# A change to a kernel

A Trainium2 kernel in raw Bass. Each change is traced through the code before it is run; then its result is given, and at the end why.

## The inputs

From the reference program:

~~~python
D_MODEL = 1024
BATCH = 1
SEQ = 1024
DEPTH = 2
CTX_LEN = 256
GRID_W = 64
Q_BLOCK = 128
ROPE_BASE = 10000.0
EPS = 1e-6
GQA_HEADS = 8
GQA_KV_HEADS = 2
GQA_HEAD_DIM = 64
MLA_HEADS = 8
MLA_Q_RANK = 256
MLA_KV_RANK = 128
MLA_NOPE_DIM = 64
MLA_ROPE_DIM = 32
MLA_V_DIM = 64
ATTN_WIDTH = GQA_HEADS * GQA_HEAD_DIM + MLA_HEADS * MLA_V_DIM
ATTN_SPLITS = (GQA_HEADS * GQA_HEAD_DIM, GQA_KV_HEADS * GQA_HEAD_DIM, GQA_KV_HEADS * GQA_HEAD_DIM,
               MLA_Q_RANK, MLA_KV_RANK, MLA_ROPE_DIM, ATTN_WIDTH)
ATTN_IN = (GQA_HEADS + 2 * GQA_KV_HEADS) * GQA_HEAD_DIM + MLA_Q_RANK + MLA_KV_RANK + MLA_ROPE_DIM + ATTN_WIDTH
HY_WIDTH = D_MODEL
HY_ORDER = 2
HY_SHORT = 3
HY_BANDS = 16
HY_EMB = 1 + 2 * HY_BANDS
HY_FFN = 64
HY_FAST_DECAY = 0.3
HY_SLOW_DECAY = 1.5
HY_DECAY_TARGET = 1e-2
CONV_CH = D_MODEL // 2
CONV_WIDTH = 31
SB_HEADS = 8
SB_HEAD_DIM = 64
SB_WIDTH = SB_HEADS * SB_HEAD_DIM
EV_IN = 2 * CONV_CH + 3 * SB_WIDTH
EV_OUT_IN = CONV_CH + SB_WIDTH
def setup_inputs(seed=0):
    out = dict(first_inputs(seed))
    for name, value in second_inputs(seed + 1).items():
        if name != "x":
            out[name + "_2"] = value
    return out
def setup_inputs(seed=0):
    import zlib
    import numpy as np
    out = dict(_drawn_inputs(seed))
    spreads = {}
    factors = {'attn_q_norm': 5.718,
     'attn_k_norm': 7.489,
     'mla_q_norm': 6.615,
     'hy_conv_b': 17.534,
     'hy_freq': 4.135,
     'ev_dw_b_2': 3.386,
     'ev_ln_b_2': 4.556,
     'ev_q_g_2': 3.668,
     'ev_k_g_2': 5.114,
     'od_rg_b_2': 25.375,
     'od_ig_b_2': 8.0,
     'hy_ffn_b2': 3.209}
    for name, (base, spread) in spreads.items():
        noise = np.random.default_rng([zlib.crc32(name.encode()), seed]).standard_normal(out[name].shape)
        drawn = base * np.exp(spread * noise) if base else spread * noise
        out[name] = __import__('jax').numpy.asarray(drawn.astype(out[name].dtype))
    for name, factor in factors.items():
        out[name] = (out[name] * factor).astype(out[name].dtype)
    return out
~~~

## The kernel

This version passes the check below. Parts that the changes do not touch are left out, as marked.

~~~python
from contextlib import ExitStack
import math
import numpy as np
import concourse.bass as bass
from concourse import mybir
F32 = mybir.dt.float32
I32 = mybir.dt.int32
ALU = mybir.AluOpType
ACT = mybir.ActivationFunctionType
AX = mybir.AxisListType
P = 128
D = 1024
# ... lines 13 to 29 left out
KEYS = CTX + L
# ... lines 31 to 270 left out
def attention_project(nc, tag, d, ident, src, n_tiles, key0, vec, with_queries, early, queries):
# ... lines 272 to 288 left out
    with ExitStack() as ctx:
# ... lines 290 to 350 left out
        with nc.Block() as block:
# ... lines 352 to 431 left out
            def _(act):
# ... lines 433 to 479 left out
                def heads_part(n, s, c):
                    for part in after_chunk[c]:
                        if part == "expand":
                            expand(n, s)
                        elif part != "low" and part % 2:
# ... lines 485 to 615 left out
            def _(pe):
# ... lines 617 to 627 left out
                    if c == 0:
                        pe.wait_ge(hT_act, signals(t + 1))
                        pe.wait_ge(hT_dve, signals(t + 1))
                    a, b = chunks[c]
                    pe.wait_ge(w_chunk_in[c], signals(16))
                    pe.wait_ge(copied, signals(t * NCH + (c + 1)))
                    for kt in range(KT):
                        mm = nc.tensor.matmul(acc[:, (s * NCH + c) % 2, 0:b - a], hT[:, s, kt, :], weights(kt, a, b),
                                              start=(kt == 0), stop=(kt == KT - 1))
                    mm.then_inc(projected, 1)
                def turn_low(n, s):
                    t = n * S + s
                    pe.wait_ge(low_ready, signals(t + 1))
                    pe.wait_ge(h_emptied[0], signals(t * (NG // 2)))
                    for j in range(3):
                        last = nc.tensor.transpose(hturn[:, 0, j, :], low[:, j * P:(j + 1) * P], ident[:, :])
                    last.then_inc(h_turned, 1)
                def expand(n, s):
                    t = n * S + s
                    pe.wait_ge(h_emptied[0], signals(t * (NG // 2) + 1))
                    pe.wait_ge(prepared, signals(2))
                    pe.wait_ge(early.ukv_in, signals(16))
                    if with_queries:
                        pe.wait_ge(queries.uq_in, signals(16))
                    for u, (kind, a, b) in enumerate(ups):
                        pe.wait_ge(up_copied, signals(t * NU + (u + 1)))
                        if kind == "q":
                            for kt in range(MQR // P):
                                mm = nc.tensor.matmul(up[:, u % 2, 0:b - a], lowT[:, kt, :], w_uq[:, kt, a:b],
                                                      start=(kt == 0), stop=(kt == MQR // P - 1))
                        else:
                            mm = nc.tensor.matmul(up[:, u % 2, 0:b - a], lowT[:, 2, :], w_ukv[:, a:b], start=True, stop=True)
                        mm.then_inc(expanded, 1)
                def turn_heads(n, s, g):
                    t = n * S + s
                    if g == 1:
                        pe.wait_ge(heads_ready, signals(t + (S + 1)))
                    pe.wait_ge(h_emptied[g % 2], signals(t * (NG // 2) + g // 2))
                    for j, h in enumerate(groups[g - 1]):
                        last = nc.tensor.transpose(hturn[0:QD, g % 2, j, :], heads[:, h, :], ident[:, :])
                    last.then_inc(h_turned, 1)
                def heads_part(n, s, c):
                    for part in after_chunk[c]:
                        if part == "low":
                            turn_low(n, s)
                        elif part == "expand":
                            expand(n, s)
                        else:
                            turn_heads(n, s, part)
                def step(n, s, prev, next):
                    for c in range(NCH):
                        project(n, s, c)
                        if prev and c in after_chunk:
                            heads_part(*before(n, s), c)
                        if next and c == NCH - 2:
                            turn_tokens(*after(n, s))
                def finish(n, s):
                    for c in after_chunk:
                        heads_part(n, s, c)
                pe.wait_ge(cols_in, signals(16 * 3))
                nc.tensor.transpose(up[:, 0, 0:3 * KT], col_rows[:, :], ident[0:3 * KT, 0:3 * KT]).then_inc(cols_turned, 1)
                pe.wait_ge(heads_in, signals(16 * 4))
                pe.wait_ge(consts, signals(7))
                nc.tensor.matmul(up[:, 1, :], one[:, :], w_row[:, :], start=True, stop=True).then_inc(rows_spread, 1)
                pe.sem_inc(copied, 2)
                pe.sem_inc(up_copied, 2)
                schedule(pe, turn_tokens, step, finish)
def stage_attention_project(nc, d, ident, early):
    with ExitStack() as ctx:
        queries = Queries(nc, ctx)
        attention_project(nc, "ctx", d, ident, d["ctx"][0], CTX // P, 0, 1, False, early, queries)
        attention_project(nc, "lat", d, ident, d["x"][0], L // P, CTX, 0, True, early, queries)
def stage_attention(nc, d, ident, ahead, rooms):
    SB = VB
    KB = KEYS // SB
    GROUPS_Q = P // SB
    PAIR = 2 * TT
    SET = 4
    SETS = PAIR // SET
    SEGMENTS = [(0, 0, 0, 1), (2, 0, 0, 1), (4, 1, 0, 2), (GQ, GKV, 1, 4)]
# ... lines 708 to 714 stand in the diff
    BANKS = [(0, 1, 2), (3, 0, 1), (2, 3, 0), (1, 2, 3)]
    PV_BANK = 4
    BACK_AT = 7 * NC + NC // 2
    with ExitStack() as ctx:
        sb, pb, sem, begin = tools(nc, ctx, "att")
        qT, kT = sb("qT", [P, 2, L]), sb("kT", [P, 2, KEYS])
        v = sb("v", [P, 2, KB, HD])
        part_max, nmax = sb("part_max", [P, 2, NCH]), sb("nmax", [P, 2])
        total, both, inv = sb("total", [P, PAIR, NCH]), sb("both", [P, SET]), sb("inv", [P, SET])
        oT, stack = sb("oT", [P, SET, GROUPS_Q, SB]), sb("stack", [P, HD])
        o = sb("o", [P, 2, TT, HD])
        acc = pb("acc", [P, 8 * NC])
        def probsT(part):
            return rooms[part % 2][:, 0:SET * KEYS].rearrange("p (t k) -> p t k", k=KEYS)
        def probs(j):
            at = SET * KEYS + j % 2 * KEYS
            return rooms[j // 2 % 2][:, at:at + KEYS]
        def scores(j, c):
            at = BANKS[j % SET][c] * NC
            return acc[:, at:at + CHUNKS[c].stop - CHUNKS[c].start]
        head_in, v_in = ([sem(f"{n}{s}") for s in range(2)] for n in ("head_in", "v_in"))
        scored, expd = ([sem(f"{n}{c}") for c in range(NCH)] for n in ("scored", "expd"))
        part_maxed, maxed, turned, stacked = (sem(n) for n in ("part_maxed", "maxed", "turned", "stacked"))
        weighted, oT_low, oT_high, backed, added, inverted, o_done = (
            sem(n) for n in ("weighted", "oT_low", "oT_high", "backed", "added", "inverted", "o_done"))
        o_free = [sem(f"o_free{s}") for s in range(2)]
        stored = [sem(f"stored{s}", software=True) for s in range(2)]
        begin(ahead[1])
        with nc.Block() as block:
            @block.sync
            def _(sp):
                def body(n, i, seg):
                    h0, k0, kstep, _ = seg
                    first = isinstance(n, int) and n == 0
                    for s in range(2):
                        kv = bass.ds(i * 2 + (k0 + s), 1) if kstep else slice(k0, k0 + 1)
                        head = bass.ds(i * 2 + (h0 + s), 1)
                        if not first:
                            sp.wait_ge(scored[NCH - 1], signals(n * PAIR - PAIR + (s + 1) * TT))
                        if kstep:
                            for e in (slice(0, HD), slice(HD, QD)):
                                sp.dma_start(qT[e, s, :], d["QT"][head, e, :].rearrange("a e t -> (a e) t")).then_inc(head_in[s], 16)
                                sp.dma_start(kT[e, s, :], d["KT"][kv, e, :].rearrange("a e t -> (a e) t")).then_inc(head_in[s], 16)
                        else:
                            for half, keys in enumerate((slice(0, KEYS), CHUNKS[NCH - 1])):
                                e = slice(half * HD, (half + 1) * HD)
                                sp.dma_start(qT[e, s, :], d["QT"][head, 0:HD, :].rearrange("a e t -> (a e) t"))\
                                    .then_inc(head_in[s], 16)
                                sp.dma_start(kT[e, s, keys], d["KT"][kv, 0:HD, keys].rearrange("a e t -> (a e) t"))\
                                    .then_inc(head_in[s], 16)
                        if not first:
                            sp.wait_ge(weighted, signals(n * (SETS * NL) - SETS * NL + (s + 1) * (SETS // 2) * NL))
                        for a in range(GROUPS_Q):
                            sp.dma_start(v[a * SB:(a + 1) * SB, s, :, :], d["V"][kv, :, :, :].rearrange("a i b e -> (a i) b e"))\
                                .then_inc(v_in[s], 16)
                n0 = 0
                for seg in SEGMENTS:
                    if seg[3] == 1:
                        body(n0, 0, seg)
                    else:
                        with sp.Fori(0, seg[3]) as i:
                            body(i + n0, i, seg)
                    n0 += seg[3]
                ahead[0](sp)
            @block.gpsimd
            def _(pool):
                def body(n, i, seg):
                    for s in range(2):
                        pool.wait_ge(o_done, signals(n * SETS + (s + 1) * (SETS // 2)))
                        cols = bass.ds(i * (2 * HD) + (seg[0] + s) * HD, HD)
                        pool.dma_start(d["o0"][:, cols].rearrange("(t p) e -> p t e", p=P), o[:, s, :, :])\
                            .then_inc(stored[s], 16)
                    for s in range(2):
                        pool.wait_ge(stored[s], n * 16 + 16)
                        pool.sem_inc(o_free[s], 1)
                with pool.Fori(0, NPAIRS) as n:
                    body(n, n, (0, 0, 0, 0))
            def at_tile(n, j):
                return (n, j) if j < PAIR else (n + 1, j - PAIR)
            def set_before(n, k):
                return (n, k - 1) if k else (n - 1, SETS - 1)
            @block.scalar
            def _(act):
                def exp(n, j):
                    act.wait_ge(maxed, signals(n * PAIR + (j + 1)))
                    if not (isinstance(n, int) and n == 0 and j < SET):
                        act.wait_ge(turned, signals(n * PAIR + (j - SET + 1)))
# ... lines 802 to 804 left out
                def take(n, k):
                    act.wait_ge(weighted, signals(n * (SETS * NL) + (k + 1) * NL))
                    for half, out in enumerate((oT_low, oT_high)):
                        at = (PV_BANK + 2 * half) * NC
                        nc.scalar.activation(oT[:, :, 2 * half:2 * half + 2, :].rearrange("p t a j -> p a t j"),
                                             acc[:, at:at + 2 * NC].rearrange("p (a x) -> p a x", a=2)[:, :, 0:SET * SB]
                                             .rearrange("p a (t j) -> p a t j", j=SB), ACT.Copy).then_inc(out, 1)
                def body(n, first, last):
                    for j in range(PAIR):
                        k, u = divmod(j, SET)
                        if u == SET - 1 and not (first and k == 0):
# ... lines 816 to 825 left out
            def _(dve):
# ... lines 827 to 834 left out
                def turn(n, j):
                    dve.wait_ge(expd[NCH - 1], signals(n * PAIR + (j + 1)))
                    k = j // SET
                    if not (isinstance(n, int) and n == 0 and k < 2):
                        dve.wait_ge(weighted, signals(n * (SETS * NL) + (k - 1) * NL))
                    nc.vector.transpose(probsT(k)[:, j % SET, :], probs(j)).then_inc(turned, 1)
                def add_totals(n, k):
                    dve.wait_ge(inverted, signals(n * SETS + k))
                    nc.vector.tensor_reduce(both[:, :], total[:, k * SET:(k + 1) * SET, :], AX.X, ALU.add).then_inc(added, 1)
# ... lines 844 to 847 left out
                def normalise(n, k):
# ... lines 849 to 853 left out
                    nc.vector.tensor_tensor(o[:, s, k % 2 * SET:(k % 2 + 1) * SET, :],
                                            acc[:, BACK_AT:BACK_AT + SET * HD].rearrange("p (t e) -> p t e", e=HD),
                                            inv[:, :].unsqueeze(2).to_broadcast([P, SET, HD]), ALU.mult).then_inc(o_done, 1)
                def body(n, first, last):
                    for j in range(PAIR):
                        k, u = divmod(j, SET)
                        closing = u == SET - 1 and not (first and k == 0)
                        if j + 1 < PAIR or not last:
                            part_maximum(*at_tile(n, j + 1), 1)
                            part_maximum(*at_tile(n, j + 1), 2)
                            maximum(*at_tile(n, j + 1))
                        if closing:
                            add_totals(*set_before(n, k))
                        turn(n, j)
                        if closing:
                            invert(*set_before(n, k))
                        if j + 2 < PAIR or not last:
                            part_maximum(*at_tile(n, j + 2), 0)
                        if closing:
                            normalise(*set_before(n, k))
                nc.vector.tensor_tensor(stack[:, :], ident[:, 0:HD], ident[:, HD:], ALU.add).then_inc(stacked, 1)
                for c in range(NCH):
                    part_maximum(0, 0, c)
                maximum(0, 0)
                part_maximum(0, 1, 0)
                body(0, True, False)
                with dve.Fori(1, NPAIRS - 1) as n:
                    body(n, False, False)
                body(NPAIRS - 1, False, True)
                add_totals(NPAIRS - 1, SETS - 1)
                invert(NPAIRS - 1, SETS - 1)
                normalise(NPAIRS - 1, SETS - 1)
            @block.tensor
            def _(pe):
                def score(n, j, c, here, following):
                    shared = here if j < PAIR else following
                    n, j = at_tile(n, j)
                    s, t = j // TT, j % TT
                    cols = slice(t * P, (t + 1) * P)
                    at = n * PAIR + j if isinstance(n, int) else None
                    if t == 0 and c == 0:
                        pe.wait_ge(head_in[s], signals(n * (16 * QK_LOADS) + 16 * QK_LOADS))
                    if c == 0 and (at is None or at > 1):
                        pe.wait_ge(expd[NCH - 1], signals(n * PAIR + (j - 1)))
                    if c and (at is None or at > 0):
                        pe.wait_ge(expd[c - 1], signals(n * PAIR + j))
                    e = slice(0, QD) if not shared else slice(HD, 2 * HD) if c == NCH - 1 else slice(0, HD)
                    nc.tensor.matmul(scores(j, c), qT[e, s, cols], kT[e, s, CHUNKS[c]], start=True, stop=True).then_inc(scored[c], 1)
                def weigh(n, k, lump):
                    s = k // 2
                    if lump == 0:
                        if k % 2 == 0:
                            pe.wait_ge(v_in[s], signals(n * (16 * V_LOADS) + 16 * V_LOADS))
                        pe.wait_ge(turned, signals(n * PAIR + (k + 1) * SET))
                        if not (isinstance(n, int) and n == 0 and k == 0):
                            pe.wait_ge(o_done, signals(n * SETS + k))
                    for b in range(*LUMPS[lump]):
                        e = slice(b % 2 * HD, (b % 2 + 1) * HD)
                        for a in range(GROUPS_Q):
                            rows = slice(a * SB, (a + 1) * SB)
                            at = (PV_BANK + a) * NC
                            mm = nc.tensor.matmul(acc[e, at:at + SET * SB].rearrange("p (t j) -> p t j", j=SB),
                                                  v[rows, s, b, :], probsT(k)[rows, :, b * SB:(b + 1) * SB],
                                                  start=(b < 2), stop=(b >= KB - 2))
                    mm.then_inc(weighted, 1)
                def back(n, k):
                    pe.wait_ge(oT_low, signals(n * SETS + (k + 1)))
                    pe.wait_ge(oT_high, signals(n * SETS + (k + 1)))
                    for t in range(SET):
                        mm = nc.tensor.matmul(acc[:, BACK_AT + t * HD:BACK_AT + (t + 1) * HD],
                                              oT[:, t, :, :].rearrange("p a j -> p (a j)"), stack[:, :], start=True, stop=True)
                    mm.then_inc(backed, 1)
                def body(n, here, following):
                    first = isinstance(n, int) and n == 0
                    for j in range(PAIR):
                        k, u = divmod(j, SET)
                        if j + 1 < PAIR or following is not None:
                            score(n, j + 1, 1, here, following)
                            score(n, j + 1, 2, here, following)
                        if j + 2 < PAIR or following is not None:
                            score(n, j + 2, 0, here, following)
                        if first and k == 0:
                            continue
                        if u < NL:
                            weigh(*set_before(n, k), u)
                        else:
                            back(*set_before(n, k))
                pe.wait_ge(stacked, signals(1))
                for c in range(NCH):
                    score(0, 0, c, True, None)
                score(0, 1, 0, True, None)
                body(0, True, True)
                with pe.Fori(1, SHARED - 1) as n:
                    body(n, True, True)
                body(SHARED - 1, True, False)
                with pe.Fori(SHARED, NPAIRS - 1) as n:
                    body(n, False, False)
                body(NPAIRS - 1, False, None)
                for lump in range(NL):
                    weigh(NPAIRS - 1, SETS - 1, lump)
                back(NPAIRS - 1, SETS - 1)
def rows_of(n, s, slots=2):
    return bass.ds(n * (slots * P) + s * P, P)
def two_halves(eng, n_tiles, front, back):
    front(0, 0)
    with eng.Fori(0, n_tiles // 2 - 1) as i:
        front(i, 1)
        back(i, 0)
        front(i + 1, 0)
        back(i, 1)
    front(n_tiles // 2 - 1, 1)
    back(n_tiles // 2 - 1, 0)
    back(n_tiles // 2 - 1, 1)
def three_parts(eng, n_tiles, front, ahead, middle, back, after, prepare=None):
    pairs = n_tiles // 2
    def pair(n, more):
        front(n + 1, 0)
        ahead(n + 1, 1)
        middle(n, 0)
        back(n, 1)
        after(n, 0)
        front(n + 1, 1)
        if more:
            ahead(n + 2, 0)
        middle(n, 1)
        back(n + 1, 0)
        after(n, 1)
    front(0, 0)
    front(0, 1)
    ahead(1, 0)
    back(0, 0)
    if prepare is not None:
        prepare()
    with eng.Fori(0, pairs - 2) as i:
        pair(i, True)
    pair(pairs - 2, False)
    middle(pairs - 1, 0)
    back(pairs - 1, 1)
    after(pairs - 1, 0)
    middle(pairs - 1, 1)
    after(pairs - 1, 1)
def nothing(n, s):
    pass
ROUTER_COLS = 32
def router_partials(nc, part, router, hT, c):
    lanes = P // ROUTER_COLS
    for kt in range(KT):
        rows = slice(kt % lanes * ROUTER_COLS, (kt % lanes + 1) * ROUTER_COLS)
        mm = nc.tensor.matmul(part[rows, c, :], router[:, kt, :], hT[:, kt, c * NC:(c + 1) * NC],
                              start=(kt < lanes), stop=(kt >= KT - lanes))
    return mm
def router_sums(nc, logits, part_rows, fold, c):
    for t in range(c * TT // 2, (c + 1) * TT // 2):
        at = t * P - c * NC
        mm = nc.tensor.matmul(logits[:, t, :], part_rows[:, c, at:at + P], fold[:, :], start=True, stop=True)
    return mm
def out_weights(sb, sem):
    return sb("weights", [P, KT, D]), [sem(f"w_in{c}") for c in range(2)]
def load_out_weights(sp, w, weights, w_in, c):
    cols = slice(c * NC, (c + 1) * NC)
    sp.dma_start(weights[:, :, cols], w.rearrange("(kt p) n -> p kt n", p=P)[:, :, cols]).then_inc(w_in[c], 16)
def weights_ahead(nc, ctx, tag, w):
    sb, _, sem, _ = tools(nc, ctx, f"{tag}_early")
    weights, w_in = out_weights(sb, sem)
    def load(sp):
        for c in range(2):
            load_out_weights(sp, w, weights, w_in, c)
    return (weights, w_in), (load, w_in)
def project_out(nc, tag, ident, src, gate, w, gain, resid, dst, final_w=None, norm=None, route=None, early=None, ahead=None):
    S = 2
    planes = len(src.shape) == 3
    with ExitStack() as ctx:
# ... lines 1026 to 1063 left out
        with nc.Block() as block:
# ... lines 1065 to 1116 left out
            def _(pool):
# ... lines 1118 to 1135 left out
                elif final_w is not None:
# ... lines 1137 to 2184 left out
        after, barred = sb("after", [P, P]), sb("barred", [P, P])
# ... lines 2186 to 2370 left out
        px, py, pr, pi = (pb(n, [P, 2, NC]) for n in ("px", "py", "pr", "pi"))
# ... lines 2372 to 3381 left out
~~~

## The check

Each version is built for the chip and then run in the instruction-level simulator with its race detector on. The run must end, and the outputs must be finite and agree with the reference within bounds. A version can fail by a data race, a semaphore race, a deadlock, NaN or inf, wrong values, a read of memory that it has not written, or a refusal by the build. The simulator fills memory that was never written with NaN and refuses most reads of bytes that still belong to an earlier tile. The race detector takes semaphore waits and drains, with what follows from them, as order. Queue order serves between TensorE's matmuls and transposes, except in the row-tile case below; on another engine it does not order a compute instruction's write after an earlier compute instruction's read, whatever the distance. It also counts as data races, when nothing orders them, two engines on one PSUM bank and 32-partition quadrant, reads included; two matmuls from different row tiles of one tiling mode into one bank and quadrant; and two Pool instructions in which different Q7 cores both read or both write the same 16 partitions, the cores being counted from each operand's start partition. A wait on an engine's compute instruction covers its earlier compute instructions. Most reads of SBUF or PSUM bytes last written under another tensor's name are refused, padding included.

## Change 1, to the kernel above

~~~diff
--- before.py
+++ after.py
@@ -708,7 +708,7 @@
     NPAIRS = sum(seg[3] for seg in SEGMENTS)
     SHARED = GQ // 2
     QK_LOADS, V_LOADS = 4, GROUPS_Q
-    LUMPS = [(0, 14), (14, 28), (28, KB)]
+    LUMPS = [(0, KB)]
     NL = len(LUMPS)
     CHUNKS = [slice(0, NC), slice(NC, 2 * NC), slice(2 * NC, KEYS)]
     NCH = len(CHUNKS)
~~~

### Trace

1. The diff has one hunk. LUMPS goes from three ranges to `[(0, KB)]`, so `NL = len(LUMPS)` goes from 3 to 1. It touches the `weighted` counts (sp, act, dve), the range of b in `weigh`, the tensor queue's branch `if u < NL`, and through it the number of `back` calls on `backed`, `oT_low`, `oT_high` and PSUM bank 7. No shape or buffer changes.

2. Constants. KEYS = 256 + 1024 = 1280. `take` covers two halves of two groups, so GROUPS_Q = 4, SB = 32 and KB = 40. TT = 8, PAIR = 16, SET = 4, SETS = 4. PV_BANK + a gives banks 4 to 7, 128 columns each. BACK_AT is the upper half of bank 7, 256 columns.

3. Do the `weighted` counts still agree? Each `weigh` ends with one `mm.then_inc(weighted, 1)`, so each set gives 1. `take` waits for n*4 + (k+1), `turn` for n*4 + (k-1), and sp for n*4 - 4 + (s+1)*2. At n=0, k=2 the turn needs 1, which is set 0 finished, the last reader of `probsT(0)`. All are scaled by NL and agree.

4. Does one lump break accumulation? b runs 0 to 39, with start at b = 0 and 1 (one per partition half) and stop at 38 and 39. The halves are different quadrants, and each row tile a has its own bank. The arithmetic is that of the three lumps in sequence.

5. The tensor body: `if u < NL: weigh(*set_before(n, k), u)` else `back(*set_before(n, k))`. Before, u = 0,1,2 weighed and u = 3 called back. Now u = 0 weighs and u = 1, 2, 3 each call `back`. For n=0, k=0 all are skipped by `continue`. For k=1: j=4 weighs set 0, and j=5, 6, 7 call back(0,0). The same holds for a middle pair. `backed` therefore rises by 3 a set instead of 1. The tail after the last body calls back once.

6. Can back(0,0) at j=5 complete? It waits `oT_low` and `oT_high` for 1. Only `take(0,0)` raises them. The scalar body guards its closing work by `u == SET - 1 and not (first and k == 0)`, so take(0,0) belongs to scalar step j=7. Its own wait, weighted >= 1, is met by j=4.

7. What must the scalar queue finish before step 7? The tensor queue, stopped inside step 5, has issued scores 1 and 2 of tile 6 and score 0 of tile 7. Scores 1 and 2 of tile 7 belong to step 6, after the blocked `back`. `exp` of tile 7 waits `maxed` >= 8, and `maximum` for tile 7 follows part_maximum of chunks 1 and 2, which need those scores.

8. Does exp of tile 7 precede take(0,0)? Lines 816 to 825 are left out. The printed signature is `body(n, first, last)`, and on the vector queue `last` serves only to suppress work for tiles past j (`if j + 1 < PAIR or not last`), with tile 0 handled in a prelude. A scalar step j that exponentiates tile j+1 is what would need `last`; then step 6 holds exp(7), ahead of take at step 7. The cycle is: tensor back(0,0) -> take(0,0) -> exp(7) -> maxed 8 -> scored of tile 7, queued behind back(0,0). If instead step j did exp(j) after take, step 6 would need only tile 6, already scored, and that cycle would not exist.

9. The other branch is followed too. Then three backs per set run, with no wait on `o_done` between them. The first back's increment can release `normalise(0,0)`, which reads bank 7 at BACK_AT on the vector engine, while the third back writes the same columns. Nothing orders that read before that write, and the Trainium skill's "PSUM — Partial Sum Buffer" page makes simultaneous access by two engines to one bank and quadrant an error. Later sets would also find `backed` three times too high. So this branch fails as well, by a data race.

10. Remaining places: the last `range(NL)` weighs once, fully; v loads wait on whole sets. Both close. The vector queue up to tile 6 needs turned and weighted values that are already reached, so it does not stop earlier.

11. Weighing: the fault is the extra early `back` at u = 1 and 2. With scalar exponentials running one tile ahead, as `last` indicates, the queues lock at n=0, j=5 on every schedule, before any repeated back can race. The forecast is a deadlock; a data race on bank 7 is the second candidate, should the hidden scalar lines be ordered the other way.

Verdict before the run: it deadlocks (chance of passing: 2 in 100).

### Result

The version deadlocked.

~~~text
DeadlockException: Deadlock detected!
simulate(): machine quiescent with 15 timeline(s) still parked — deadlock:
  Core 0: PE waits for ACT, ACT waits for DVE, DVE waits for PE.
  The program has branches, so an instruction said to be still to come may never run.
  Core 0: PE is stuck at I-4061 (EventSemaphore, just before kernel.py:923): att_oT_low (Sem221) is 1 and must be >= 2. ACT I-2860 (Activat
~~~

## Trying a fix

Step 8 found it: `PE` parks in `back` on `att_oT_low`, 1 against 2 (likely none against one, if unprinted `signals` adds one), closing `PE`, `ACT`, `DVE`; the message is cut there. `NL` = 1 lets `else` call `back` thrice; one call at `u == SET - 1` is needed.

~~~diff
--- before.py
+++ after.py
@@ -937,5 +937,5 @@
                         if u < NL:
                             weigh(*set_before(n, k), u)
-                        else:
+                        elif u == SET - 1:
                             back(*set_before(n, k))
                 pe.wait_ge(stacked, signals(1))
~~~

With one lump, `weigh` runs at u = 0, nothing at u = 1 and 2, and `back` at u = 3, after the scores that the scalar queue needs. `backed` rises once a set again, so the repeated writes of bank 7 go as well. The waits on `weighted` scale with `NL`, and `o_done` still orders the next set. The remaining risk is a left-out line that relies on three lumps; none is visible. Chance of passing: 92 in 100.

The patched version passed the check.

The run confirms that one `back` per set, at u = 3, ends the deadlock; the patched version was not run on a chip. The patch cures the fault and adds no wait. It gives up nothing of the change: `LUMPS` stays one range. The tail already called `back` once, so no other printed place needs mending. That `signals` adds one is a guess at a left-out line, which the pass does not test.

## Why change 1 failed

A queue stopped at a wait cannot issue what follows, so a wait must not depend on work queued behind it. The rule comes from the code and the message. The Trainium skill's "Debugging Trainium Hangs" page names an unsatisfiable set of waits as a usual cause of hangs, so a chip would be expected to hang too; this was not run. With `NL` = 3 the bare `else:` meant u = 3 alone, which protected these lines before the change.

The trace in hindsight. The forecast of a deadlock was right; the message does not print n or j, so the place named in step 11 is inferred. Step 5 decided it, by counting three `back` calls a set, and step 7 by listing the scores left behind the blocked one. Step 8 rested on the left-out scalar lines and inferred the place of `exp` from `last`; the result supports that inference, since ACT waits for DVE and DVE for PE. The plain threshold of 1 in step 6 fits the printed 2 if `signals` adds one, which is likely but not printed. The race of step 9 was not reported. Step 10 names the wrong waits for the vector queue: its printed lines never wait on `turned`, and at n = 0 `turn` waits on `weighted` only from k = 2, that is from tile 8.

To carry over. When a change alters a constant that splits a loop between an `if` and a bare `else`, count how often and at which steps the `else` body now runs, and check whether its waits depend on work queued behind it on the same engine.
